# A change to a kernel

A Trainium2 kernel in raw Bass. Each change is traced through the code before it is run; then its result is given, and at the end why.

## The inputs

From the reference program:

~~~python
D_MODEL = 1024
BATCH = 1
SEQ = 1024
DEPTH = 1
N_META = 16
EPS = 1e-6
POOL_WINDOWS = (2, 4, 8, 16)
N_POOL_GROUPS = 4
D_POOL = D_MODEL // 2
POOL_GROUP = D_POOL // N_POOL_GROUPS
N_HEADS = 8
D_LAT = D_MODEL // 8
N_IDX_HEADS = 8
D_IDX = 32
INDEX_SCALE = (N_IDX_HEADS ** -0.5) * (D_IDX ** -0.5)
ATTN_SCALE = D_LAT ** -0.5
Q_BLOCK = 128
TOP_K_MAX = 256
D_CONV = D_MODEL // 2
CONV_WIDTH = 3
N_BRANCH = 3
D_FF = -(-8 * D_MODEL // (3 * 256)) * 256
SPLITS = (D_POOL, N_HEADS * D_LAT, D_LAT, N_IDX_HEADS * D_IDX, D_IDX,
          N_IDX_HEADS, D_CONV, D_CONV, D_CONV, N_BRANCH * D_MODEL)
N_IN = sum(SPLITS)
MEM_LEN = 256
HEAD_DIM = 64
CHUNK = 128
A_GROUPS = 4
A_WIDTH = D_MODEL // 2
A_GROUP_W = A_WIDTH // A_GROUPS
SWA_HEADS = 4
SWA_KV_HEADS = 2
SWA_WIDTH = SWA_HEADS * HEAD_DIM
SWA_KV_WIDTH = SWA_KV_HEADS * HEAD_DIM
WINDOW = 128
MEM_HEADS = 4
MEM_WIDTH = MEM_HEADS * HEAD_DIM
MIX_WIDTH = A_WIDTH + SWA_WIDTH + MEM_WIDTH
N_BUCKETS = 32
NEG = -1e30
def setup_inputs(seed=0):
    out = dict(first_inputs(seed))
    for name, value in second_inputs(seed + 1).items():
        if name != "x":
            out[name + "_2"] = value
    return out
def setup_inputs(seed=0):
    import zlib
    import numpy as np
    out = dict(_drawn_inputs(seed))
    spreads = {}
    factors = {'b_gate': 8.0,
     'kv_norm_g': 3.459,
     'mem_norm_g_2': 8.0,
     'v_norm_g_2': 17.576,
     'v_norm_b_2': 41.808,
     'attn_sinks_2': 129.772,
     'b_spatial_2': 5.51,
     'rel_bias_2': 28.044}
    for name, (base, spread) in spreads.items():
        noise = np.random.default_rng([zlib.crc32(name.encode()), seed]).standard_normal(out[name].shape)
        drawn = base * np.exp(spread * noise) if base else spread * noise
        out[name] = __import__('jax').numpy.asarray(drawn.astype(out[name].dtype))
    for name, factor in factors.items():
        out[name] = (out[name] * factor).astype(out[name].dtype)
    return out
~~~

## The kernel

This version passes the check below. Parts that the changes do not touch are left out, as marked.

~~~python
from contextlib import ExitStack
import numpy as np
import concourse.bass as bass
from concourse import mybir
ALU = mybir.AluOpType
ACT = mybir.ActivationFunctionType
F32 = mybir.dt.float32
F32R = mybir.dt.float32r
P = 128
D = 1024
KD = D // P
S = 1024
# ... lines 13 to 21 left out
BANK = 512
NB = S // P
# ... lines 24 to 123 left out
def build(nc, I, out, scratch):
# ... lines 125 to 169 left out
    with ExitStack() as ctx:
        at = [1152]
        def place(name, shape, dt, offset=None):
            if offset is None:
                offset = at[0]
                at[0] += -(-int(np.prod(shape[1:])) * 4 // 32) * 32
            return nc.alloc_sbuf_tensor_at(name, shape, dt, offset=offset)
        def sem(name):
            return ctx.enter_context(nc.semaphore(name))
        x_hi = place("x_hi", [P, KD, T], F32R)
        x_lo = place("x_lo", [P, KD, T], F32R)
# ... lines 181 to 224 left out
        ST = at[0]
# ... lines 226 to 310 left out
            return place(name, [P, BANK], F32, RB + 4 * S * m + 2 * S * h)
        a_st = [[[piece(f"a{par}{who}{h}", 4 * par + 2 * who + h, 0) for h in range(2)] for who in range(2)] for par in range(2)]
        a_cmb = [piece(f"ac{k}", k, 1) for k in range(4)]
        def sr(low, s):
            k = s % SLOTS
            if s >= 5 * HJ - 1:
                return (x_lo if low else x_hi)[:, k, BANK:S]
            return x_hi[:, k, 0:BANK] if not low else x_lo[:, k, 0:BANK] if k < 4 else x_hi[:, k + 2, 0:BANK]
        d1 = place("d1", [P, 4, BANK], F32, W_RAW)
        d2 = place("d2", [P, 4, BANK], F32, W_RAW + BLOCK)
        late = [place(f"late{f}", [P, BANK], F32, 1152 + f // 2 * KD * T * 4 + (6 + f % 2) * T * 4 + BANK * 4) for f in range(4)]
        d4 = [late[f][:, :] for f in range(4)]
        acc2 = [[place(f"acc2{st}", [P, BANK], F32, (30 - 12 * st) * S + 1152 + 2 * KD * T * 4 + 6 * KD * P * 4), late[st]] for st in range(2)]
        n_sq2 = [place("n_sqa", [P, 2, BANK], F32, RA + 24 * S), place("n_sqb", [P, 2, BANK], F32, ST + 8 * S)]
        RS = 1152 + 2 * KD * T * 4 + 6 * KD * P * 4
        x2_s = place("x2_s", [P, 4, S], F32, RA + 16 * S)
        memt_hi = place("memt_hi", [P, KD, MEM], F32R, RS)
        memt_lo = place("memt_lo", [P, KD, MEM], F32R, RS + 8 * S)
        vln_lo = place("vln_lo", [P, NB, BANK], F32R, RA + 16 * S)
        vd_hi = place("vd_hi", [P, NB, 2, P], F32R, RA)
        vd_lo = place("vd_lo", [P, NB, 2, P], F32R, RA + 8 * S)
        kd_hi = place("kd_hi", [P, 2, S], F32R, RA + 16 * S)
        kd_lo = place("kd_lo", [P, 2, S], F32R, RA + 24 * S)
        wy = place("wy", [P, NB, BANK], F32, RA)
        mem_junk = place("mem_junk", [P, 2, D], F32, W_RAW + 16 * S)
        av_s = place("av_s", [P, 4, S], F32, RB)
        vln_hi = place("vln_hi", [P, NB, BANK], F32R, RB + 16 * S)
        mq_hi = place("mq_hi", [P, 2, S], F32R, RB)
        mq_lo = place("mq_lo", [P, 2, S], F32R, RB + 8 * S)
        sq_hi = place("sq_hi", [P, 2, S], F32R, RB + 16 * S)
        sq_lo = place("sq_lo", [P, 2, S], F32R, RB + 24 * S)
        x2_tok = place("x2_tok", [P, NB, D], F32, RB)
        yz = place("yz", [P, KD, S], F32, RS)
        mem_tok = place("mem_tok", [P, 2, D], F32, RS + 16 * S)
        kd_f = place("kd_f", [P, 2, S], F32, RS + 16 * S)
        vgb = place("vgb", [P, BANK], F32, RS + 24 * S)
        vbb = place("vbb", [P, BANK], F32, RS + 26 * S)
        bsp = place("bsp", [P, 4, P], F32, RS + 28 * S)
# ... lines 349 to 354 stand in the diff
        wo_lo = [place(f"wo_lo{n}", [P, D], F32R, o + 4 * S) for n, o in enumerate(wo_at)]
        mk_hi = place("mk_hi", [P, 2, MEM], F32R, ST)
        mk_lo = place("mk_lo", [P, 2, MEM], F32R, ST + 2 * S)
        mv_hi = place("mv_hi", [P, 2, MEM], F32R, ST + 4 * S)
        mv_lo = place("mv_lo", [P, 2, MEM], F32R, ST + 6 * S)
        bias = place("bias", [P, 4, 2 * P], F32, ST + 8 * S)
        wt_both = place("wt_both", [P, 4, 2, P], F32R, ST + 12 * S)
        wt_hi, wt_lo = wt_both[:, :, 0, :], wt_both[:, :, 1, :]
        vn_s = place("vn_s", [P, 2, BANK], F32, ST + 16 * S)
        mv_f = place("mv_f", [P, 2, MEM], F32, RS + 16 * S)
        rb_s = place("rb_s", [4, SWA_SPAN], F32, ST + 22 * S)
        btoe = place("btoe", [P, 4, 2 * P], F32, ST + 24 * S)
        p_s = place("p_s", [P, 2, 4, 2 * P], F32, ST + 12 * S)
        p2_hi = place("p2_hi", [P, 2, BANK], F32R, ST + 20 * S)
        p2_lo = place("p2_lo", [P, 2, BANK], F32R, ST + 24 * S)
        z_s = place("z_s", [P, BANK], F32, RS + 32 * S)
        assert ST + 28 * S <= 229344
        fg_row = place("fg_row", [P, D], F32, ST + 24 * S)
        pg = place("pg", [P, D], F32, ST + 12 * S)
        sq_junk = place("sq_junk", [P, 2, BANK], F32, ST + 16 * S)
        ps = ctx.enter_context(nc.psum_tensor("ps", [P, 8, BANK], F32))
        x_load = [sem(f"x_load{r}") for r in range(9)]
        vec_load, const_ready, vec_full, vec_ready = sem("vec_load"), sem("const_ready"), sem("vec_full"), sem("vec_ready")
        xr_full, xr_dve, xr_act, xts_store = sem("xr_full"), sem("xr_dve"), sem("xr_act"), sem("xts_store")
        raw_load = [sem("raw_load0"), sem("raw_load1")]
        whi_done, wlo_done, lin_full, pair_full = sem("whi_done"), sem("wlo_done"), sem("lin_full"), sem("pair_full")
        sq_done, ms_done, inv_done, rt_done, xs_done = sem("sq_done"), sem("ms_done"), sem("inv_done"), sem("rt_done"), sem("xs_done")
        xt_full, xhi_done, xlo_done = sem("xt_full"), sem("xhi_done"), sem("xlo_done")
        csq_done, craw_done, cms_done, cinv_done = sem("csq_done"), sem("craw_done"), sem("cms_done"), sem("cinv_done")
        crt_done, cn_done, chi_done, clo_done = sem("crt_done"), sem("cn_done"), sem("chi_done"), sem("clo_done")
        ckhi_done, cklo_done, wtok_done = sem("ckhi_done"), sem("cklo_done"), sem("wtok_done")
        kif_done, kihi_done, kilo_done, ki_copies = sem("kif_done"), sem("kihi_done"), sem("kilo_done"), sem("ki_copies")
        qihi_done, qilo_done = sem("qihi_done"), sem("qilo_done")
        relu_done, score_acc, topk_step, mask_ready = sem("relu_done"), sem("score_acc"), sem("topk_step"), sem("mask_ready")
        u_done, pool_step, pool_sub, pooled_done = sem("u_done"), sem("pool_step"), sem("pool_sub"), sem("pooled_done")
        mixf_done, brhi_done, brlo_done = sem("mixf_done"), sem("brhi_done"), sem("brlo_done")
        q_copied, q_store = sem("q_copied"), [sem("q_store0"), sem("q_store1")]
        gate_done, y_done, gated, gate_used = sem("gate_done"), sem("y_done"), sem("gated"), sem("gate_used")
# ... lines 393 to 410 left out
        zt_done, b_done = sem("zt_done"), sem("b_done")
# ... lines 412 to 426 left out
        SCORES = [(b, k0 + ch * w, w, hg) for b in range(NB) for k0, nch, w in pieces(b) for ch in range(nch) for hg in range(2)]
        SCORE_SLOTS = [(key, half) for key in [("u", 3, j) for j in range(3)] + [("q", m, j) for m in range(KD) for j in range(2)]
                       for half in range(2)]
        SCORES_TO = [sum(blk <= b for blk, _, _, _ in SCORES) for b in range(NB)]
        def scores_behind(kind, m, j, half):
            if ((kind, m, j), half) not in SCORE_SLOTS:
                return range(0)
            i, n = SCORE_SLOTS.index(((kind, m, j), half)), len(SCORE_SLOTS)
# ... lines 435 to 439 left out
        LOGITS_TO = [sum(4 * len(pieces(b)) for b, _ in GROUPS[:n + 1]) for n in range(len(GROUPS))]
# ... lines 441 to 450 left out
        am_done, AM_DONE_0 = cv_v, 4
        wdt_done, WDT_DONE_0 = cv_sum, 4
        xl_even, XL_EVEN_0 = gated, 8
        pre_done, PRE_DONE_0 = gate_used, 16
        wt_store, WT_STORE_0 = ki_copies, 112
        qparts_store, QPARTS_0 = x_load[0], 32
        four_load, FOUR_0 = x_load[3:7], 16
        wd_load, WD_LOAD_0 = x_load[0], 64
        x2g_done, X2G_0 = wsp_done, 1
        rest_load, REST_LOAD_0 = xts_store, 16 * KD
        rest_done, REST_DONE_0 = pool_step, 18
        hs1_store, HS1_0 = xts_store, REST_LOAD_0 + 128 * NB
        h_load, H_LOAD_0 = xres_load, 64
        xt_load, XT_LOAD_0 = [xres_load, q_load, vec_load, ki_copies], [0, 128, 160, 48]
        raw_pair, RAW_PAIR_0 = x_load[1:3], [16, 16]
        wst_load, WST_LOAD_0 = x_load[3:7], [144, 144, 144, 144]
        sst_load, SST_LOAD_0 = x_load[7:9] + g1_load, [16, 16, 128, 128]
        as_store, AS_STORE_0 = [q_load, vec_load], [192, 224]
        x2_copied, X2_0 = craw_done, 3
        memhi_done, MEMHI_0 = csq_done, 3
        wthi_done, WTHI_0 = chi_done, 1
        rb_done, RB_0 = crt_done, 1
        av_done, AV_0 = u_done, 3 * 4
        lnrt_done, LNRT_0 = rt_done, 3
        vlnhi_done, VLNHI_0 = xhi_done, 3 * KD
        bias_done, BIAS_0 = wtok_done, 1
        au_done, AU_0 = mixf_done, 8
        mkhi_done, MKHI_0 = kihi_done, 1
        mvf_done, MVF_0 = kif_done, 3
        mvthi_done, MVTHI_0 = ckhi_done, 3
        skf_done, SKF_0 = q_copied, 2 * KD
        svf_done, SVF_0 = g1_done, 2 * KD
        svhi_done, SVHI_0 = brhi_done, 12
        sqhi_done, SQHI_0 = qihi_done, 4
        mqhi_done, MQHI_0 = qhi_done, NB
        zs_done, ZS_0 = gate_done, 4 * KD
        zcopy_done, ZCOPY_0 = y_done, 4 * KD
# ... lines 488 to 493 stand in the diff
        kdhi_done, KDHI_0 = ohi_done, len(GROUPS)
        memlo_done, MEMLO_0 = ms_done, 7
        wtlo_done, WTLO_0 = clo_done, 1
        mklo_done, MKLO_0 = kilo_done, 1
        mvtlo_done, MVTLO_0 = cklo_done, 3
        sp_sum, SPSUM_0 = masked, LOGITS_TO[-1]
        sp_done, SP_0 = m_acc, 2 * KD
        svlo_done, SVLO_0 = olo_done, len(GROUPS) // 2
        mixs_store, MIXS_0 = q_store[0], 64
        mixl_load, MIXL_0 = q_store[1], 64
        ofhi_done, OFHI_0 = vec_ready, 1
        oflo_even, OFLO_EVEN_0 = const_ready, 5
        oflo_odd, OFLO_ODD_0 = vec_full, 1
        sqlo_done, SQLO_0 = qilo_done, 4
        mqlo_done, MQLO_0 = norm_done, 3 * len(GROUPS)
        pnorm_done, PNORM_0 = pool_sub, 4
        vn_sub, VSUB_0 = xs_done, KD
        vn_done, VN_0 = gy_done, 2 * KD
        xn_done, XN_0 = cn_done, 1
        nm2_done, NM2_0 = nm_done, 4 * len(GROUPS)
        pn_done, PN_0 = score_acc, 4 * len(SCORES)
        p2lo_done, P2LO_0 = ptlo_done, CHUNKS_TO[-1]
        yloa_done, YLOA_0 = mlo_done, 2 * KD
        vlnlo_done, VLNLO_0 = pooled_done, 4
        kdlo_done, KDLO_0 = brlo_done, 12
        ylob_done, YLOB_0 = qlo_done, 4 * NB
        pv_full, PV_0 = pv_step, CHUNKS_TO[-1]
        up_full, UP_0 = xt_full, 24
        lg_full, LG_0 = pair_full, 4 * len(SCORES) + LOGITS_TO[-1]
        def released2(key, j):
            kind, m = key
            if kind == "z":
                return (zs_done, ZS_0 + 2 * (m - 4) + j + 1) if m >= 4 else (zcopy_done, ZCOPY_0 + 4 * m + j + 1)
            if kind == "au" and m < 2:
                return au_done, AU_0 + 2 * j + m + 1
            s, before, per = {"av": (av_done, AV_0, 2), "au": (au_done, AU_0, 2), "mk": (mklo_done, MKLO_0, 1), "mv": (mvf_done, MVF_0, 1),
                              "sk": (skf_done, SKF_0, 4), "sv": (svf_done, SVF_0, 2), "sq": (sqlo_done, SQLO_0, 2),
# ... lines 531 to 542 left out
        UNITS2 = [(b, kind) for b in range(NB) for kind in range(2)]
# ... lines 544 to 547 left out
        TURN_AT = {t: i for i, t in enumerate((n, kc) for n in range(len(UNITS2)) for kc in key_chunks(n))}
# ... lines 549 to 613 left out
        def x_source(y):
            prod, k = FIRST[y // 4], y % 4
            return {"P1": mix[:, k, half(0)], "P2": mix[:, 4 + k, half(0)], "A21": mix[:, k, half(1)], "P4": mix[:, 4 + k, half(1)], "P7": wdr[:, k, :],
                    "P5": mix[:, 4 + k, half(1)], "P6": mix[:, k, half(1)], "P3": mix[:, 4 + k, half(0)]}[prod]
        def added(z):
            return z if z < 8 else z - 1
        def half(h):
# ... lines 621 to 637 left out
        def _(sp):
# ... lines 639 to 660 left out
            def load_gate(n):
# ... lines 662 to 664 left out
                sp.dma_start(g1h[:, n % 2, :], g1_scratch[m][:, half(h)]).then_inc(g1_load[n % 2], 16)
# ... lines 666 to 695 left out
            for p, key in enumerate(PANELS):
# ... lines 697 to 758 left out
                if key == ("wo1", 3):
                    for i in range(KD):
                        sp.wait_ge(h_done, i + 1)
                        sp.dma_start(h_scratch[i][:, half(0)], mix[:, i, half(0)]).then_inc(hs_store, 16)
# ... lines 763 to 767 left out
            for m in range(KD):
                sp.wait_ge(h_done, KD + m + 1)
                sp.dma_start(h_scratch[m][:, half(1)], mix[:, m, half(1)]).then_inc(hs1_store, 16)
# ... lines 771 to 847 left out
            for key in PANELS2[6:]:
# ... lines 849 to 853 left out
                if key == ("wout", 2):
                    for n in range(4):
                        sp.wait_ge(x2_store[n], 32)
                    sp.wait_ge(lg_full, LG_0 + len(UNITS2))
# ... lines 858 to 860 left out
                    sp.wait_ge(pv_full, PV_0 + len(UNITS2))
# ... lines 862 to 869 left out
        def _(pe):
# ... lines 871 to 995 left out
            def pooled_behind(j, half):
                if (j, half) == (0, 1):
                    for n in range(4, 8):
                        pooled_product(n)
            def scored_product(kind, m, chunks):
                def behind(j, half):
                    for n in scores_behind(kind, m, j, half):
# ... lines 1003 to 1395 left out
            def logits2(n):
                blk, kind = UNITS2[n]
# ... lines 1398 to 1410 left out
                mm.then_inc(lg_full, 1)
# ... lines 1412 to 1419 left out
            def values2(n):
                blk, kind = UNITS2[n]
                if n >= 1:
                    pe.wait_ge(pvg_done, 2 * n)
                pe.wait_ge(p2lo_done, P2LO_0 + TURN_AT[n, 1] + 1)
                for c in range(2):
                    chunks = key_chunks(n)
                    for kc in chunks:
                        if kind:
                            v_hi, v_lo = mv_hi[:, kc, P * c:P * c + P], mv_lo[:, kc, P * c:P * c + P]
                        else:
                            v_hi, v_lo = vd_hi[:, blk - 1 + kc, c, :], vd_lo[:, blk - 1 + kc, c, :]
                        for i, (a, r) in enumerate(((v_hi, p2_hi), (v_hi, p2_lo), (v_lo, p2_hi))):
                            mm = pe.matmul(ps[:, 3, 2 * P * c:2 * P * c + 2 * P], a, r[:, kc, 2 * P * c:2 * P * c + 2 * P],
                                           start=kc == chunks[0] and i == 0, stop=kc == chunks[-1] and i == 2)
                mm.then_inc(pv_full, 1)
            def z_quarter(n):
                key, t0 = ("z", n // 4), 2 * P * (n % 4)
                p = AT2[key]
                pe.wait_ge(wlo_done, p + 1)
                if n == 0:
                    pe.wait_ge(zs_done, ZS_0 + 8)
                else:
                    pe.wait_ge(zcopy_done, ZCOPY_0 + n)
                for k in range(KD):
                    for i, (wt, r) in enumerate(((w_hi, x_hi), (w_hi, x_lo), (w_lo, x_hi))):
                        mm = pe.matmul(ps[:, 0, 0:2 * P], wt[:, p % 2, P * k:P * k + P], r[:, k, t0:t0 + 2 * P],
                                       start=k == 0 and i == 0, stop=k == KD - 1 and i == 2)
                mm.then_inc(lin_full, 1)
            logits2(0)
            linear(("z", 7), 0, x_hi, x_lo, *HALF[0])
            logits2(1)
            linear(("z", 7), 1, x_hi, x_lo, *HALF[1])
            logits2(2)
            for n in range(len(UNITS2)):
                if n >= 1:
                    values2(n - 1)
                turn2(n)
                z_quarter(n)
                if n + 3 < len(UNITS2):
                    logits2(n + 3)
# ... lines 1461 to 1473 stand in the diff
                    mm = out_step(0, k, b)
                    if k == KD - 1:
                        mm.then_inc(lin_full, 1)
            for b in range(NB):
                pe.wait_ge(wy_done, WY_0 + b + 1)
                for k in range(KD):
                    mm = out_step(1, k, b)
                mm.then_inc(lin_full, 1)
        @block.scalar
        def _(act):
            def split(p):
                if p >= PB2 + len(PANELS2):
                    return
                act.wait_ge(raw_load[p % 2], 16 * (p // 2 + 1))
                if p >= 2:
                    act.wait_ge(lin_full, through(p - 2))
                act.copy(w_hi[:, p % 2, 0:width(p)], w_raw[:, p % 2, 0:width(p)]).then_inc(whi_done, 1)
            def split_behind(key):
                split(PANEL_AT[key] + 2)
            def tile(key, j):
                act.wait_ge(lin_full, TILE_AT[key, j] + 1)
                return tile_bank(key, j)
            for name, row in VEC.items():
                n = int(np.prod(I[name].shape)) // P
                a = I[name]
                a = a.rearrange("(n p) -> n p", p=P) if len(a.shape) == 1 else (
                    a[0].rearrange("(n p) -> n p", p=P) if len(a.shape) == 2 else a[0].rearrange("t (n p) -> (t n) p", p=P))
                act.dma_start(vec_rows[row:row + n, :], a).then_inc(vec_load, 16)
            def squared(r):
                k = tile_rows(r)
                n = SQUARES_ACT.index(r)
                act.wait_ge(x_load[r], 32 if r == 0 else 16)
                if n >= 2:
                    act.wait_ge(sq_done, n - 1)
                act.activation(junk[0:k, n % 2, :], x_tok[0:k, r, :], ACT.Square, accum_out=ss[0:k, r:r + 1]).then_inc(sq_done, 1)
            def root_of_rows(gi):
                tiles = XGROUPS[gi][1]
# ... lines 1511 to 1588 left out
            def rectified(kind, m, j, half):
                for n in scores_behind(kind, m, j, half):
# ... lines 1591 to 1712 left out
            def evict(i):
                key, j = BEHIND[i]
                m = key[1]
                if key[0] == "g1":
# ... lines 1717 to 1719 left out
                    act.activation(g1_ring[:, m % 2, half(j)], ps[:, b, :], ACT.Sigmoid, bias=v("b_gate", KD + m)).then_inc(g1_done, 1)
# ... lines 1721 to 1782 left out
            def squares(h, m):
# ... lines 1784 to 1787 left out
                act.activation(n_sq[:, m % 2, :], mix[:, m, half(h)], ACT.Square).then_inc(sqa_done, 1)
# ... lines 1789 to 1865 left out
            def final_squares(z):
                m, h = FINAL[z]
                act.wait_ge(dn_done, 9 + z if z < 8 else 24 if z < 12 else 13 + z)
                for st in range(2):
# ... lines 1870 to 1872 left out
                    act.activation(dst, mix[:, m, half(h)], ACT.Square, scale=v("final_g", m) if st else 1.0).then_inc(sq2_done, 1)
# ... lines 1874 to 1981 left out
            def u_tile(m, j):
                t0, w = HALF[j]
                b = tile2(("au", m), j)
                act.activation(yz[:, m, t0:t0 + w], ps[:, b, :], ACT.Gelu_apprx_tanh).then_inc(au_done, 1)
# ... lines 1986 to 2068 left out
            for kind, hi, done in (("sq", sq_hi, sqhi_done), ("mq", mq_hi, mqhi_done)):
                for m in range(2):
                    for j, (t0, w) in enumerate(HALF):
                        b = tile2((kind, m), j)
                        act.copy(hi[:, m, t0:t0 + w], ps[:, b, :]).then_inc(done, 1)
                    behind2((kind, m))
            act.wait_ge(kd_copies, 32)
            act.copy(kd_hi[:, :, :], kd_f[:, :, :]).then_inc(kdhi_done, 1)
            act.wait_ge(kdlo_done, KDLO_0 + 1)
            act.wait_ge(svlo_done, SVLO_0 + 4)
            def exps2(n):
                blk, kind = UNITS2[n]
                k0 = P if n == 0 else 0
                act.wait_ge(nm2_done, NM2_0 + n + 1)
                if n >= 2:
                    act.wait_ge(pt_full, TURN_AT[n - 2, 1] + 1)
                for h in range(4):
                    src = ps[:, logit_bank(n) + h // 2, 2 * P * (h % 2) + k0:2 * P * (h % 2) + 2 * P]
                    act.activation(p_s[:, n % 2, h, k0:2 * P], src, ACT.Exp, bias=nm2[:, n % 2, h:h + 1], scale=DH ** -0.5 if kind else 1.0,
                                   accum_out=rs2[:, n % 2, h:h + 1]).then_inc(e2_done, 1)
                if not kind:
                    act.wait_ge(mx_step2, UNITS2[n][0] + 1)
                    act.activation(se2[:, n % 2, :], se2[:, n % 2, :], ACT.Exp).then_inc(b_done, 1)
            for m in range(4, 8):
                if m == 7:
                    exps2(0)
                for j, (t0, w) in enumerate(HALF):
                    if m == 7 and j == 1:
                        exps2(1)
                    b = tile2(("z", m), j)
                    act.activation(yz[:, m, t0:t0 + w], ps[:, b, :], ACT.Silu).then_inc(zs_done, 1)
                behind2(("z", m))
            def y_high(m):
                act.wait_ge(zt_done, min(2 * m + 2, NB))
                if m >= 4:
                    act.wait_ge(pvg_done, 2 * len(UNITS2))
                act.copy(x_hi[:, m, 0:S], yz[:, m, :]).then_inc(yhi_done, 1)
            def z_copied(n):
                act.wait_ge(lin_full, TICK2[("z", n // 4), n % 4] + 1)
                if n >= 2 and n % 2 == 0:
# ... lines 2109 to 2114 stand in the diff
                    if n >= 1:
                        act.wait_ge(pv_full, PV_0 + n)
                    act.copy(p2_hi[:, kc, :], ps[:, 6 + kc, :]).then_inc(p2hi_done, 1)
# ... lines 2118 to 2125 stand in the diff
                    act.activation(z_s[:, :], z_s[:, :], ACT.Silu).then_inc(zg_done, 1)
                if n % 4 == 3:
                    behind2(("z", n // 4))
            def out_high(k):
                p = AT2["wout", k]
                act.wait_ge(raw_load[p % 2], 16 * (p // 2 + 1))
# ... lines 2132 to 2142 stand in the diff
            out_high(3)
            y_high(6)
            y_high(7)
            for k in range(4, KD):
                out_high(k)
            for b in range(NB):
                act.wait_ge(lin_full, TICK2[("wout", KD - 1), b] + 1)
                act.copy(wy[:, b, :], ps[:, b, :]).then_inc(wy_done, 1)
            for b in range(NB):
                act.wait_ge(wy_done, WY_0 + b + 1)
                if b >= 2:
                    act.wait_ge(wysq_done, WYSQ_0 + b - 1)
                act.activation(sq_junk[:, b % 2, :], wy[:, b, :], ACT.Square, accum_out=osum[:, 0, b:b + 1]).then_inc(wysq_done, 1)
            for b in range(NB):
                act.wait_ge(lin_full, TICK2[("wout", KD - 1), NB + b] + 1)
                if b < 2:
                    act.wait_ge(wysq_done, WYSQ_0 + NB - 1 + b)
                else:
                    act.wait_ge(ysq_done, YSQ_0 + b - 1)
                act.activation(sq_junk[:, b % 2, :], ps[:, b, :], ACT.Square, accum_out=osum[:, 1, b:b + 1]).then_inc(ysq_done, 1)
                act.wait_ge(os_step, 3 * b + 3)
                act.activation(osum[:, 2, b:b + 1], osum[:, 2, b:b + 1], ACT.Sqrt).then_inc(osrt_done, 1)
        @block.vector
        def _(dve):
            def bank(key, j):
                return tile_bank(key, j)
            dve.wait_ge(rb_const, 2)
            dve.memset(relb[32:33, :], NEG).then_inc(rb_const, 1)
            def squared(r):
                dve.wait_ge(x_load[r], 16)
                dve.tensor_tensor_reduce(sq_out[:, r % 2, :], x_tok[:, r, :], x_tok[:, r, :], 1.0, 0.0, ALU.mult, ALU.add, ss[:, r:r + 1]).then_inc(ms_done, 1)
            def row_factors(gi):
                tiles = XGROUPS[gi][1]
                k = tile_rows(tiles[0])
                a, z = tiles[0], tiles[-1] + 1
                dve.wait_ge(sq_done, (2, 4, 5)[gi])
                if gi < 2:
                    dve.wait_ge(ms_done, (2, 5)[gi])
# ... lines 2181 to 2393 left out
            def mixed_low(j, m):
                dve.wait_ge(mhi_done, KD * j + m + 1)
                dve.tensor_tensor(x_lo[:, m, half(j)], mh[j][:, m, :], x_hi[:, m, half(j)], ALU.subtract).then_inc(mlo_done, 1)
# ... lines 2397 to 2447 left out
            def normalized(z):
                m, h = PIECES[z]
                dve.wait_ge(rs_full, h + 1)
                dve.scalar_tensor_tensor(out=mix[:, m, half(h)], in0=mix[:, m, half(h)], scalar=v("norm2_g", m), in1=ps[:, 6 - h, :],
# ... lines 2452 to 2459 left out
            for h in range(2):
                for m in range(KD):
# ... lines 2462 to 2465 left out
                    dve.tensor_tensor(mix[:, m, half(h)], ps[:, bank(key, 0), :], xtr[:, n % 4, :], ALU.add).then_inc(h_done, 1)
# ... lines 2467 to 2500 left out
            for k in range(4):
                dve.wait_ge(hn_done, HN_DONE_0 + 8 + k + 1)
                dve.tensor_tensor(wdr[:, k, :], mix[:, k, half(0)], mix[:, k, half(1)], ALU.subtract).then_inc(s0_done, 1)
            for k in range(4):
                dve.wait_ge(xh_done, 12 + k + 1)
                dve.wait_ge(*low_x(12 + k))
                dve.tensor_tensor(mix[:, 4 + k, half(1)], mix[:, 4 + k, half(1)], mix[:, k, half(1)], ALU.add).then_inc(s0_done, 1)
            for k in range(16, 20):
                x_low(k)
            for k in range(4):
# ... lines 2511 to 2513 left out
                dve.tensor_tensor(mix[:, k, half(1)], mix[:, 4 + k, half(1)], mix[:, k, half(0)], ALU.subtract).then_inc(s0_done, 1)
# ... lines 2515 to 2517 left out
            for k in range(4):
                dve.wait_ge(s0_done, S0_DONE_0 + 8 + k + 1)
                dve.wait_ge(*low_x(4 + k))
                dve.tensor_tensor(mix[:, 4 + k, half(0)], mix[:, 4 + k, half(0)], mix[:, k, half(1)], ALU.subtract).then_inc(s0_done, 1)
# ... lines 2522 to 2611 left out
            def down_sums(p):
                for f in range(4):
# ... lines 2614 to 2621 left out
                    else:
# ... lines 2623 to 2627 left out
                        dve.tensor_tensor(mix[:, m, half(h)], mix[:, m, half(h)], bank_, ALU.add).then_inc(dn_done, 1)
                        if p == 5:
                            m, h = FINAL[12 + f]
                            dve.wait_ge(pre_done, PRE_DONE_0 + PRE_AT[6] + f + 1)
                            dve.tensor_tensor(mix[:, m, half(h)], mix[:, m, half(h)], bank_, ALU.add).then_inc(dn_done, 1)
# ... lines 2633 to 2763 left out
            for n in range(8):
# ... lines 2765 to 2776 left out
                dve.tensor_tensor(yz[:, g, BANK * h:BANK * h + BANK], yz[:, g, BANK * h:BANK * h + BANK], vn_s[:, n % 2, :], ALU.mult).then_inc(sp_done, 1)
# ... lines 2778 to 2783 left out
            for kind, hi, lo, hi_done, before, lo_done in (("sq", sq_hi, sq_lo, sqhi_done, SQHI_0, sqlo_done), ("mq", mq_hi, mq_lo, mqhi_done, MQHI_0, mqlo_done)):
                for m in range(2):
                    for j, (t0, w) in enumerate(HALF):
                        dve.wait_ge(hi_done, before + 2 * m + j + 1)
                        dve.tensor_tensor(lo[:, m, t0:t0 + w], ps[:, lb((kind, m), j), :], hi[:, m, t0:t0 + w], ALU.subtract).then_inc(lo_done, 1)
            dve.wait_ge(bias_done, BIAS_0 + 2)
            dve.wait_ge(sink_done, 1)
            def maxima(n):
                blk, kind = UNITS2[n]
# ... lines 2793 to 2795 left out
                dve.wait_ge(lg_full, LG_0 + n + 1)
# ... lines 2797 to 2805 left out
                dve.wait_ge(mx_step, first + 1)
                dve.tensor_reduce(mx2[:, s_, :], lg[:, :, k0:2 * P], mybir.AxisListType.X, ALU.max).then_inc(mx_step, 1)
                dve.wait_ge(mx_step, first + 2)
                dve.tensor_tensor(mx2[:, s_, :], mx2[:, s_, :], sink[:, :], ALU.max).then_inc(mx_step, 1)
                dve.wait_ge(mx_step, first + 3)
                dve.tensor_scalar(nm2[:, s_, :], mx2[:, s_, :], -1.0, None, ALU.mult).then_inc(nm2_done, 1)
            def sink_share(n):
                blk, kind = UNITS2[n]
                if not kind:
                    dve.wait_ge(mx_step, MX + 4 * (n // 2) + 3)
                    dve.tensor_tensor(se2[:, n % 2, :], sink[:, :], mx2[:, n % 2, :], ALU.subtract).then_inc(mx_step2, 1)
            def normed(n):
                blk, kind = UNITS2[n]
                s_ = n % 2
                k0 = P if n == 0 else 0
                dve.wait_ge(e2_done, E2_0 + 4 * n + 4)
                if not kind:
                    dve.wait_ge(b_done, blk + 1)
                    dve.tensor_tensor(rs2[:, s_, :], rs2[:, s_, :], se2[:, s_, :], ALU.add).then_inc(pn_step, 1)
                    dve.wait_ge(pn_step, 3 * blk + 1)
                dve.reciprocal(rs2[:, s_, :], rs2[:, s_, :]).then_inc(pn_step, 1)
                dve.wait_ge(pn_step, 3 * blk + 2 + kind)
                for h in range(4):
                    dve.tensor_scalar(p_s[:, s_, h, k0:2 * P], p_s[:, s_, h, k0:2 * P], rs2[:, s_, h:h + 1], None, ALU.mult).then_inc(pn_done, 1)
            maxima(0)
            sink_share(0)
            normed(0)
            maxima(1)
            dve.wait_ge(zs_done, ZS_0 + 8)
            def z_product(i):
                m, t0 = i // 2, BANK * (i % 2)
                dve.wait_ge(zg_done, i + 1)
                dve.tensor_tensor(yz[:, m, t0:t0 + BANK], yz[:, m, t0:t0 + BANK], z_s[:, :], ALU.mult).then_inc(zt_done, 1)
            def gated_values(n):
                blk, kind = UNITS2[n]
                dve.wait_ge(pv_full, PV_0 + n + 1)
                o = ps[:, 3, :].rearrange("p (c u t) -> p c u t", c=2, u=2)
                for u in range(2):
# ... lines 2844 to 2850 stand in the diff
                    maxima(n + 2)
                for kc in key_chunks(n):
                    t = TURN_AT[n, kc]
                    dve.wait_ge(p2hi_done, P2HI_0 + t + 1)
                    if n >= 1:
                        dve.wait_ge(pv_full, PV_0 + n)
                    dve.tensor_tensor(p2_lo[:, kc, :], ps[:, 6 + kc, :], p2_hi[:, kc, :], ALU.subtract).then_inc(p2lo_done, 1)
                if n >= 1:
                    gated_values(n - 1)
                if n >= 2 and n % 2 == 0:
                    z_product(n // 2 - 1)
                if n + 2 < len(UNITS2):
# ... lines 2863 to 2873 stand in the diff
                dve.wait_ge(wysq_done, WYSQ_0 + b + 1)
                dve.tensor_tensor(osum[:, 2, b:b + 1], osum[:, 0, b:b + 1], osum[:, 1, b:b + 1], ALU.add).then_inc(os_step, 1)
                dve.wait_ge(os_step, 3 * b + 1)
                dve.tensor_scalar(osum[:, 2, b:b + 1], osum[:, 2, b:b + 1], 1.0 / D, EPS, ALU.mult, ALU.add).then_inc(os_step, 1)
                dve.wait_ge(os_step, 3 * b + 2)
                dve.reciprocal(osum[:, 2, b:b + 1], osum[:, 2, b:b + 1]).then_inc(os_step, 1)
                dve.wait_ge(osrt_done, b + 1)
                if b >= 4:
                    dve.wait_ge(o_store[b % 4], 16)
                dve.scalar_tensor_tensor(out=o_s[b % 4][:, 0:BANK], in0=wy[:, b, :], scalar=osum[:, 2, b:b + 1], in1=pg[:, 0:BANK],
                                         op0=ALU.mult, op1=ALU.mult).then_inc(on_done, 1)
                dve.scalar_tensor_tensor(out=o_s[b % 4][:, BANK:D], in0=ps[:, b, :], scalar=osum[:, 2, b:b + 1], in1=pg[:, BANK:D],
                                         op0=ALU.mult, op1=ALU.mult).then_inc(on_done, 1)
                dve.wait_ge(on_done, 2 * b + 2)
                dve.wait_ge(x2g_done, X2G_0 + b + 1)
                dve.tensor_tensor(o_s[b % 4][:, BANK:D], o_s[b % 4][:, BANK:D], x2_tok[:, b, BANK:D], ALU.add).then_inc(oa_done, 1)
        @block.gpsimd
        def _(pool):
            pool.memset(ident[:, :], 0.0).then_inc(const_ready, 1)
            pool.memset(ones[:, :], 1.0).then_inc(const_ready, 1)
            pool.memset(causal[:, :], 0.0).then_inc(const_ready, 1)
            pool.memset(anti[:, :], 0.0).then_inc(rb_const, 1)
            pool.memset(relb[:, :], 0.0).then_inc(rb_const, 1)
            pool.wait_ge(const_ready, 3)
            pool.affine_select(out=ident[:, :], in_=ident[:, :], compare_op=ALU.not_equal, fill=1.0, base=0,
                               pattern=[[-1, P]], channel_multiplier=1).then_inc(const_ready, 1)
            pool.affine_select(out=causal[:, :], in_=causal[:, :], compare_op=ALU.is_ge, fill=FILL, base=0,
                               pattern=[[-1, P]], channel_multiplier=1).then_inc(const_ready, 1)
            pool.wait_ge(rb_const, 2)
            pool.affine_select(out=anti[:, :], in_=anti[:, :], compare_op=ALU.not_equal, fill=1.0, base=1 - P,
                               pattern=[[1, P]], channel_multiplier=1).then_inc(rb_const, 1)
            def split(p):
                if p >= PB2 + len(PANELS2):
                    return
                pool.wait_ge(whi_done, p + 1)
                n = width(p)
                step = n // 4 if p < 2 or PANEL_AT["g1", 0] <= p < PB2 or PANEL_AT["q", 0] <= p <= PANEL_AT["q", KD - 1] else n
                for a in range(0, n, step):
# ... lines 2912 to 3149 left out
            def with_residual(p, pieces):
                for f in pieces:
# ... lines 3152 to 3158 left out
                    pool.tensor_tensor(mix[:, m, half(h)], mix[:, m, half(h)], src, ALU.add).then_inc(pre_done, 1)
# ... lines 3160 to 3197 left out
            for n in range(4):
                pool.wait_ge(x2_store[n], 32)
            def ln_low(n):
                m, h = n // 2, n % 2
                pool.wait_ge(vlnhi_done, VLNHI_0 + n + 1)
                o = (slice(None), slice(4 * h, 4 * h + 4), slice(P * m, P * m + P))
                pool.tensor_tensor(vln_lo[o], vn_s[:, n % 2, :].rearrange("p (b c) -> p b c", b=4), vln_hi[o], ALU.subtract).then_inc(vlnlo_done, 1)
            for m in range(4):
                if m:
                    ln_low(2 * m - 2)
                behind2(("av", m))
                if m:
                    ln_low(2 * m - 1)
            ln_low(6)
            behind2(("au", 2))
            ln_low(7)
            behind2(("au", 3))
            behind2(("sk", 0))
            behind2(("sv", 0))
            for kind in ("sq", "mq"):
                for m in range(2):
                    behind2((kind, m))
            pool.wait_ge(kdhi_done, KDHI_0 + 1)
            pool.tensor_tensor(kd_lo[:, :, :], kd_f[:, :, :], kd_hi[:, :, :], ALU.subtract).then_inc(kdlo_done, 1)
            def in_quarters(lo, raw, hi, p):
                pool.wait_ge(whi_done, p + 1)
                for n in range(4):
                    o = slice(2 * P * n, 2 * P * n + 2 * P)
                    low = pool.tensor_tensor(lo[:, o], raw[:, o], hi[:, o], ALU.subtract)
                low.then_inc(wlo_done, 1)
            def behind_gate(m):
                p = AT2["z", m] + 2
                if m != 3:
                    assert width(p) == KD * P
                    in_quarters(w_lo[:, p % 2, :], w_raw[:, p % 2, :], w_hi[:, p % 2, :], p)
                else:
                    behind2(("z", m))
# ... lines 3235 to 3241 stand in the diff
                in_quarters(out_weights(k)[1], w_raw[:, p % 2, :], out_weights(k)[0], p)
            y_low(1)
            behind2(("z", 3))
# ... lines 3245 to 3253 stand in the diff
                pool.tensor_tensor(x2_tok[:, b, :], x2_tok[:, b, :], fg_row[:, :], ALU.mult).then_inc(x2g_done, 1)
            for b in range(NB):
                pool.wait_ge(x2g_done, X2G_0 + b + 1)
                pool.wait_ge(on_done, 2 * b + 1)
                pool.tensor_tensor(o_s[b % 4][:, 0:BANK], o_s[b % 4][:, 0:BANK], x2_tok[:, b, 0:BANK], ALU.add).then_inc(ob_done, 1)
_INS = ["x", "meta", "norm1_g", "w_in", "b_gate", "pool_w", "pool_scale", "w_a", "kv_norm_g", "w_b", "conv_w", "w_c", "w_o",
        "norm2_g", "w_gate_up", "w_down", "final_g", "mem_2", "pre_norm_g_2", "post_norm_g_2", "mem_norm_g_2",
        "w_in_2", "w_mem_kv_2", "v_norm_g_2", "v_norm_b_2", "w_spatial_2", "b_spatial_2", "attn_sinks_2", "rel_bias_2", "w_out_2"]
def kernel(**inputs):
    import concourse.bacc as bacc
    from concourse.bass_utils import run_bass_kernel_spmd
    nc = bacc.Bacc("TRN2", target_bir_lowering=False, num_devices=1, dynamic_dma_scratch_size=1024)
    arrays, I = {}, {}
    for name in _INS:
        a = np.ascontiguousarray(inputs[name])
        arrays[f"in_{name}"] = a
        I[name] = nc.dram_tensor(f"in_{name}", a.shape, mybir.dt.from_np(a.dtype), kind="ExternalInput").ap()
    arrays["in_bucket_table"] = bucket_table()
    I["bucket_table"] = nc.dram_tensor("in_bucket_table", (64, SWA_SPAN), F32, kind="ExternalInput").ap()
    out = nc.dram_tensor("out_0", (1, S, D), F32, kind="ExternalOutput").ap()
    scratch = {name: nc.dram_tensor(f"{name}_scratch", (KD, P, S), F32, kind="Internal").ap() for name in ("q", "g1")}
    scratch["qi"] = nc.dram_tensor("qi_scratch", (2, 2, P, S), F32, kind="Internal").ap()
    scratch["h"] = nc.dram_tensor("h_scratch", (KD, P, S), F32, kind="Internal").ap()
    scratch["xt"] = nc.dram_tensor("xt_scratch", (KD, P, T), F32, kind="Internal").ap()
    scratch["as"] = nc.dram_tensor("as_scratch", (7, FC // 2, P, BANK), F32, kind="Internal").ap()
    scratch["wt"] = nc.dram_tensor("wt_scratch", (4, FC // 2, P, BANK), F32, kind="Internal").ap()
    scratch["x2"] = nc.dram_tensor("x2_scratch", (S, D), F32, kind="Internal").ap()
    scratch["rb"] = nc.dram_tensor("rb_scratch", (4, SWA_SPAN), F32, kind="Internal").ap()
    build(nc, I, out, scratch)
    return run_bass_kernel_spmd(nc, [arrays], core_ids=[0]).results[0]["out_0"]
~~~

## The check

Each version is built for the chip and then run in the instruction-level simulator with its race detector on. The run must end, and the outputs must be finite and agree with the reference within bounds. A version can fail by a data race, a semaphore race, a deadlock, NaN or inf, wrong values, a read of memory that it has not written, or a refusal by the build. The simulator fills memory that was never written with NaN and refuses most reads of bytes that still belong to an earlier tile.

## Change 1, to the kernel above

~~~diff
--- before.py
+++ after.py
@@ -349,6 +349,8 @@
         sv_f = place("sv_f", [P, S], F32, RS + 24 * S)
         w_sp = place("w_sp", [P, 4, P], F32, RS + 32 * S)
         onehot = place("onehot", [64, SWA_SPAN], F32, RS + 34 * S)
+        y0_hi = place("y0_hi", [P, S], F32R, ST)
+        y0_lo = place("y0_lo", [P, S], F32R, ST + 8 * S)
         o_s = [place(f"o_s{n}", [P, D], F32, ST + (0, 4, 8, 20)[n] * S) for n in range(4)]
         wo_at = [RA + 16 * S, RA + 24 * S] + [RS + 8 * S * n for n in range(4)]
         wo_hi = [place(f"wo_hi{n}", [P, D], F32R, o) for n, o in enumerate(wo_at)]
@@ -488,6 +490,7 @@
         e2_done, E2_0 = exp_done, 4 * len(GROUPS)
         p2hi_done, P2HI_0 = pthi_done, CHUNKS_TO[-1]
         yhi_done, YHI_0 = mhi_done, 2 * KD
+        YHI_AT = {1: 2, 2: 3, 0: 4, 3: 5, 4: 6, 5: 7, 6: 8, 7: 9}
         wy_done, WY_0 = cv_in, 32
         wysq_done, WYSQ_0 = sq_done, 5
         ysq_done, YSQ_0 = cv_tap, 12
@@ -1461,13 +1464,15 @@
             values2(len(UNITS2) - 1)
             def out_step(half, k, b):
                 hi, lo = out_weights(k)
-                for i, (y, w) in enumerate(((x_hi, hi), (x_lo, hi), (x_hi, lo))):
-                    mm = pe.matmul(ps[:, b, :], y[:, k, P * b:P * b + P], w[:, half * BANK:half * BANK + BANK],
+                y_hi, y_lo = (y0_hi, y0_lo) if (half, k) == (0, 0) else (x_hi[:, k, :], x_lo[:, k, :])
+                for i, (y, w) in enumerate(((y_hi, hi), (y_lo, hi), (y_hi, lo))):
+                    mm = pe.matmul(ps[:, b, :], y[:, P * b:P * b + P], w[:, half * BANK:half * BANK + BANK],
                                    start=k == 0 and i == 0, stop=k == KD - 1 and i == 2)
                 return mm
+            pe.wait_ge(zcopy_done, ZCOPY_0 + len(UNITS2))
             for k in range(KD):
                 pe.wait_ge(wlo_done, AT2["wout", k] + 1)
-                pe.wait_ge(ylob_done if k % 2 else yloa_done, (YLOB_0 if k % 2 else YLOA_0) + k // 2 + 1)
+                pe.wait_ge(*((ylob_done, YLOB_0 + k // 2 + 1) if k % 2 else (yloa_done, YLOA_0 + (1, 2, 4, 5)[k // 2])))
                 for b in ((0, 1, 2, 4, 5, 6, 7, 3) if k == 0 else range(NB)):
                     if k == 0 and b == 3:
                         pe.wait_ge(pvg_done, 2 * len(UNITS2))
@@ -2109,6 +2114,10 @@
                     act.wait_ge(zt_done, n // 2)
                 o = 2 * P * (n % 2)
                 act.copy(z_s[:, o:o + 2 * P], ps[:, 0, 0:2 * P]).then_inc(zcopy_done, 1)
+            def first_y_high():
+                act.wait_ge(lg_full, LG_0 + len(UNITS2))
+                act.wait_ge(zt_done, 2)
+                act.copy(y0_hi[:, :], yz[:, 0, :]).then_inc(yhi_done, 1)
             for n in range(len(UNITS2)):
                 for kc in key_chunks(n):
                     act.wait_ge(pt_full, TURN_AT[n, kc] + 1)
@@ -2118,8 +2127,9 @@
                 if n + 2 < len(UNITS2):
                     exps2(n + 2)
                 z_copied(n)
+                if n + 2 == len(UNITS2):
+                    first_y_high()
                 if n + 1 == len(UNITS2):
-                    y_high(0)
                     y_high(1)
                 if n % 2:
                     act.wait_ge(zcopy_done, ZCOPY_0 + n + 1)
@@ -2132,11 +2142,12 @@
                 if k < 4:
                     act.wait_ge(lg_full, LG_0 + len(UNITS2))
                 else:
-                    act.wait_ge(yloa_done, YLOA_0 + (2 if k < 6 else 4))
+                    act.wait_ge(yloa_done, YLOA_0 + (3 if k < 6 else 5))
                     act.wait_ge(ylob_done, YLOB_0 + (2 if k < 6 else 4))
                 act.copy(out_weights(k)[0], w_raw[:, p % 2, :]).then_inc(whi_done, 1)
-            for m in range(2, 4):
-                y_high(m)
+            y_high(2)
+            y_high(0)
+            y_high(3)
             out_high(2)
             y_high(4)
             y_high(5)
@@ -2844,7 +2855,7 @@
                     y = yz[DH * u:DH * u + DH, 4 + 2 * kind:6 + 2 * kind, P * blk:P * blk + P]
                     dve.tensor_tensor(y, y, o[DH * u:DH * u + DH, :, u, :], ALU.mult).then_inc(pvg_done, 1)
             def y_low(m):
-                dve.wait_ge(yhi_done, YHI_0 + m + 1)
+                dve.wait_ge(yhi_done, YHI_0 + YHI_AT[m])
                 dve.tensor_tensor(x_lo[:, m, 0:S], yz[:, m, :], x_hi[:, m, 0:S], ALU.subtract).then_inc(yloa_done, 1)
             for n in range(len(UNITS2)):
                 if n + 2 < len(UNITS2):
@@ -2863,11 +2874,15 @@
                     sink_share(n + 2)
                 if n + 1 < len(UNITS2):
                     normed(n + 1)
-            y_low(0)
+                if n + 2 == len(UNITS2):
+                    dve.wait_ge(yhi_done, YHI_0 + 1)
+                    dve.tensor_tensor(y0_lo[:, :], yz[:, 0, :], y0_hi[:, :], ALU.subtract).then_inc(yloa_done, 1)
             gated_values(len(UNITS2) - 1)
             z_product(NB - 1)
-            for m in range(2, KD, 2):
-                y_low(m)
+            y_low(2)
+            y_low(0)
+            y_low(4)
+            y_low(6)
             dve.wait_ge(pg_load, 16)
             for b in range(NB):
                 dve.wait_ge(ysq_done, YSQ_0 + b + 1)
@@ -3235,7 +3250,7 @@
             for m in (4, 5, 6, 7, 0, 1, 2):
                 behind_gate(m)
             def y_low(m):
-                pool.wait_ge(yhi_done, YHI_0 + m + 1)
+                pool.wait_ge(yhi_done, YHI_0 + YHI_AT[m])
                 pool.tensor_tensor(x_lo[:, m, 0:S], yz[:, m, :], x_hi[:, m, 0:S], ALU.subtract).then_inc(ylob_done, 1)
             def out_low(k):
                 p = AT2["wout", k]
@@ -3245,9 +3260,11 @@
             out_low(2)
             y_low(3)
             out_low(3)
+            out_low(4)
             y_low(5)
+            out_low(5)
             y_low(7)
-            for k in range(4, KD):
+            for k in range(6, KD):
                 out_low(k)
             for b in range(NB):
                 pool.wait_ge(x2_load, 32)
~~~

### Trace

1. Hunks in order.
- Placement: `y0_hi` at `ST`, `y0_lo` at `ST + 8 * S`, both [P, S] F32R, 4·S bytes each.
- `YHI_AT` maps chunk m to its rank on `yhi_done`.
- PE `out_step` takes y0 for (half 0, k 0). A `zcopy_done` wait is added, and even k wait `yloa_done` at 1, 2, 4, 5.
- ACT: `first_y_high` is defined and called at n = 14. `y_high(0)` moves behind `y_high(2)`. `out_high` for k ≥ 4 waits 3 or 5.
- DVE: `y_low` waits use `YHI_AT`. A y0_lo subtraction is added at n = 14, and the later order is 2, 0, 4, 6.
- Pool: `y_low` waits use `YHI_AT`. `out_low(4)` and `out_low(5)` move before `y_low(5)` and `y_low(7)`.

2. Placement, in bytes from ST with S = 1024. y0_hi covers 0 to 4S, which is `mk_hi` (0 to 2S), `mk_lo` (2S to 4S) and `o_s[0]`. y0_lo covers 8S to 12S, which is `bias` (4·256·4 = 4S) and `o_s[2]`. `mv_hi` starts at 4S, and `p_s` and `wt_both` start at 12S, so neither is touched. The arena does not grow.

3. Can y0_hi overwrite mk while logits still read it? `UNITS2` has 16 entries, and the last kind-1 unit is 15. `first_y_high` begins with `act.wait_ge(lg_full, LG_0 + len(UNITS2))`, so all 16 logits are complete. `logits2(15)` is issued in PE trip 12, and ACT has already needed it through nm2 for `exps2(15)` in trip 13. The wait is met and orders the overwrite.

4. Can y0_lo overwrite bias while a maximum reads it? DVE calls `maxima(14)` in trip 12 and `maxima(15)` in trip 13; the subtraction stands in trip 14. The reading lines inside maxima are left out, but each call goes through `mx_step` waits and ends in nm2_done. ACT consumes that before exps2(14) and exps2(15), and DVE then waits on ACT's yhi tick. If PE reads bias in a logit instead, lg_full at 16 covers it. Either reader precedes the write.

5. Is yz[:, 0, :] final when copied? `z_product(i)` uses m = i // 2, so chunk 0 is products 0 and 1, run in DVE trips 2 and 4. `act.wait_ge(zt_done, 2)` covers both. `gated_values` touches chunks 4 to 7 only. The DVE read back of its own product is covered through zt_done, then ACT, then `yhi_done`.

6. Does trip 14 lock up? ACT trip 14 copies p2_hi, then z_copied(14) waits zt_done 7. That is z_product(6), which DVE runs in trip 14 before the new wait; it needs zg_done 7, given by ACT in trip 13. z_copied(14) also needs z_quarter(14), behind turn2(14), whose probabilities came from `normed(14)` in DVE trip 13. DVE finishes normed(15) before waiting on yhi, so turn2(15) is not held back either. PE values2(13) needs p2lo of trip 13. No cycle appears here.

7. yhi_done count. ACT order is y0 (1), y_high(1) in trip 15 (2), y_high(2) (3), y_high(0) (4), y_high(3) (5), then chunks 4, 5, 6, 7 at 6, 7, 8, 9. `YHI_AT = {1: 2, 2: 3, 0: 4, 3: 5, 4: 6, 5: 7, 6: 8, 7: 9}` agrees entry by entry. All increments come from one engine, in order.

8. yloa_done count. DVE gives y0_lo 1, chunk 2 gives 2, chunk 0 gives 3, chunk 4 gives 4, chunk 6 gives 5. PE waits 1 for k = 0, 2 for k = 2, 4 for k = 4 and 5 for k = 6, as `(1, 2, 4, 5)[k // 2]` says. In half 1, k = 0 reads x_hi and x_lo chunk 0. PE passed the value 4 in half 0, so chunk 0 (value 3) and the y_high(0) it waited for are complete. ylob_done keeps the order 1, 3, 5, 7 for k // 2 + 1.

9. Does any y write hit x while z_quarter still reads all k of x_hi and x_lo? The trip-14 copy goes to y0 only. The first write of x_hi is y_high(1), after z_copied(15), which waits the tick of z_quarter(15). Every x_lo write waits yhi ≥ 2 or later, hence stands behind that too.

10. PSUM banks at the start of `out_step`. PE could now arrive before ACT has read bank 0, since yloa 1 comes in trip 14. `pe.wait_ge(zcopy_done, ZCOPY_0 + len(UNITS2))` requires z_copied(15).
- Logit banks: `logit_bank` is left out, but exps2(15) is in ACT trip 13, before that copy, and it waits on nm2_done from maxima.
- Banks 6 and 7: values2(15) on PE waited p2lo of turn (15, 1), and DVE's subtraction waited p2hi.
- Bank 3: it is taken last, behind `pe.wait_ge(pvg_done, 2 * len(UNITS2))`.

The Trainium skill page on PSUM makes two engines on one bank and quadrant an error, and each pair here has an ordering edge.

11. wo buffers over yz. `wo_at` entries 2 to 5 are RS + 0, 8S, 16S, 24S, each hi then lo, so each pair covers two yz chunks. `out_weights` is left out, but the old waits fit k = 4 over chunks 0 and 1, k = 5 over 2 and 3, k = 6 over 4 and 5, k = 7 over 6 and 7. For k = 4 and 5, yloa 3 means y0, 2 and 0 are done, and ylob 2 means 1 and 3. For k = 6 and 7, 5 and 4 mean all. The old value 2 would have missed chunk 0; 3 does not.

12. Pool order. `out_low(4)` needs out_high(4), which needs y_low(3), already before it on Pool. It writes chunk 1, whose low part is finished. `out_low(5)` writes chunk 3, likewise finished. out_high(5) needs only yloa 3 and ylob 2 plus its raw panel, whose slot is freed by out_low(3). out_high(6) needs y_low(7), which follows out_low(5), and out_low(5) needs only the earlier out_high(5). The SP load waits in this region are partly left out, but panels are still freed in ascending order. No ring forms.

13. DVE tail. gated_values(15) waits pv_full 16; PE reaches values2(15) without needing anything DVE does later. z_product(7) then releases y_high(3), which stands after y_high(2) and y_high(0). y_low(2) waits 3 and y_low(0) waits 4, both reachable.

14. When do o_s[0] and o_s[2] overwrite y0? DVE waits `ysq_done`, which needs half-1 lin_full ticks from PE, behind every half-0 k = 0 product. DVE's own read of y0_hi precedes yloa 1, which PE waited on. Ordered.

15. Legality and values. ACT copies fp32 into F32R in SBUF and DVE subtracts into F32R, as the x_hi and x_lo forms do. `y[:, P * b:P * b + P]` is [128, 128] for both sources, inside 1024 columns. The three products hi·hi, lo·hi and hi·lo are kept, and the start and stop flags are unchanged. The copy and split of chunk 0 are the same numbers in both places.

16. Ticks above the bases: mhi_done rises by 9 and mlo_done by 5. No printed later wait uses either with another base; some alias lines are left out.

17. Weighing. No fault was met. The riskiest new access is PE writing bank 0 early in half 0, closed by the zcopy_done wait at 16. Next is y0_hi over mk, closed by the lg_full wait. The forecast is that the check will be passed.

Verdict before the run: it passes the check (chance of passing: 90 in 100).

### Result

The version passed the check. It also gave the right result on a Trainium2 chip.

## Why change 1 passed

A near version failed with a data race:

~~~text
PsumBankConflict: PSUM bank conflict (core 0): Activation READ(ps) and the earlier PE WRITE(ps) both use PSUM bank 0, partitions 0-31, and nothing orders them: the earlier instruction is PE instruction #10010 and engine Activation is only synchronized with PE instructions through #9995.
Prior Instruction I-13354 :  PE Matmult out=[dt.float32@ps_set:[[4096, 128], [1, 512]]] in=[dt.float32r@w_lo_53_set+1024:[[2048, 128], [1, 512]], dt.float32r@y0_hi_221_set:[[1024, 128], [1, 128]]] start_tensor_calc=False stop_tensor_calc=False tile_size=(128, 128) tile_position=(0, 0) 
[cut]
~~~

From that version to this one:

~~~diff
--- before.py
+++ after.py
@@ -1470,4 +1470,5 @@
                                    start=k == 0 and i == 0, stop=k == KD - 1 and i == 2)
                 return mm
+            pe.wait_ge(zcopy_done, ZCOPY_0 + len(UNITS2))
             for k in range(KD):
                 pe.wait_ge(wlo_done, AT2["wout", k] + 1)
~~~

The easiest break was PSUM bank 0. `z_quarter(15)` writes `ps[:, 0, 0:2 * P]`, and ACT reads it back in `z_copied(15)`. The first `out_step(0, 0, 0)` then reuses that bank.

In the kernel before the change, `y_high(0)` stood after `z_copied(15)`, so PE's wait for the first `yloa_done` also covered the read. Now the first `yhi_done` comes from `first_y_high()` at n = 14, so `YLOA_0 + 1` can be met before ACT's last read. PE's other link to ACT, through `values2(15)`, goes back only to the `p2_hi` copies of trip 15, which precede `z_copied(15)`.

`pe.wait_ge(zcopy_done, ZCOPY_0 + len(UNITS2))` supplies the missing edge: the 16th increment belongs to that read.

The near version differs by this line alone. Its message gives bank 0, an Activation read and a PE matmul with `y0_hi` and `w_lo`, which is the k = 0, i = 2 product of half 0. The message does not print the read; it is likely the `z_s` copy of `z_copied(15)`. The rule comes from the message and from the Trainium skill's PSUM page: two engines on one bank and quadrant must be ordered, since the hardware does not arbitrate. The near version on the chip: not run.

The trace in hindsight. Step 10 decided it: PE "could now arrive before ACT has read bank 0", closed by the wait for 16 copies. The near run confirms that exposure. The recounts hold: `yhi_done` ranks 1 to 9, `yloa_done` 1 to 5, `zt_done` 7 met by `z_product(6)`, and `out_low(4)` and `out_low(5)` over yz chunks 1 and 3.

Step 4 (reads inside `maxima`), step 10 (`logit_bank`), step 11 (`out_weights`), step 12 (SP loads) and step 16 (aliases) rested partly on left-out lines. The passing check settles those doubts for the simulator, and the chip run gave the right result. Step 10 could have named the earlier protection, `y_high(0)` standing after `z_copied(15)`.

To carry over. When a producer step is moved earlier in an engine's stream, list every PSUM read that its semaphore used to cover, and check that the next PE write to that bank still waits for the last such read.
